# A change to a kernel

A Trainium2 kernel in raw Bass. Each change is traced through the code before it is run; then its result is given, and at the end why.

## The inputs

From the reference program:

~~~python
D_MODEL = 1024
BATCH = 1
SEQ = 256
DEPTH = 1
MIX_WIDTH = 512
N_BRANCH = 4
MLA_HEADS = 8
QK_NOPE = 64
QK_ROPE = 32
V_HEAD = 64
Q_LORA = 384
KV_LORA = 256
ROPE_THETA = 10000.0
Q_BLOCK = 128
POOL_WINDOWS = (2, 4, 8, 16)
POOL_GROUP = MIX_WIDTH // 4
SSD_HEADS = 8
SSD_HEADDIM = 64
SSD_GROUPS = 2
SSD_STATE = 64
SSD_CHUNK = 128
CONV_WIDTH = 4
SSD_XBC = SSD_HEADS * SSD_HEADDIM + 2 * SSD_GROUPS * SSD_STATE
LRU_BLOCKS = 8
LRU_BLOCK = MIX_WIDTH // LRU_BLOCKS
LRU_C = 8.0
D_FF = 4 * D_MODEL
PLE_DIM = 256
EPS = 1e-6
SPLIT_SIZES = (Q_LORA, KV_LORA, QK_ROPE,
               MIX_WIDTH,
               MIX_WIDTH, SSD_XBC, SSD_HEADS,
               MIX_WIDTH, MIX_WIDTH,
               N_BRANCH * D_MODEL)
IN_COLS = sum(SPLIT_SIZES)
DEPTH_2 = 2
HEAD_DIM = 64
N_HEADS = D_MODEL // HEAD_DIM
ATTN_WIDTH = N_HEADS * HEAD_DIM
ATTN_SCALE = HEAD_DIM ** -0.5
N_MIXERS = 4
ROW_CHUNK = 128
REL_BUCKETS = 32
REL_MAX_DIST = 2048
SB_CLIP = 60.0
NSA_KV_HEADS = 4
def setup_inputs(seed=0):
    out = dict(first_inputs(seed))
    for name, value in second_inputs(seed + 1).items():
        if name != "x":
            out[name + "_2"] = value
    return out
def setup_inputs(seed=0):
    import zlib
    import numpy as np
    out = dict(_drawn_inputs(seed))
    spreads = {}
    factors = {'q_norm': 8.0,
     'kv_norm': 2.879,
     'lru_b_a': 60.42,
     'lru_b_i': 30.833,
     'g_ple': 4.548,
     'rel_table_2': 6.982,
     'ln2_g_2': 8.77,
     'ln2_b_2': 11.67,
     'ssd_conv_b': 4.332}
    for name, (base, spread) in spreads.items():
        noise = np.random.default_rng([zlib.crc32(name.encode()), seed]).standard_normal(out[name].shape)
        drawn = base * np.exp(spread * noise) if base else spread * noise
        out[name] = jnp.asarray(drawn.astype(out[name].dtype))
    for name, factor in factors.items():
        out[name] = (out[name] * factor).astype(out[name].dtype)
    return out
~~~

## The kernel

This version passes the check below. Parts that the changes do not touch are left out, as marked.

~~~python
from contextlib import ExitStack
import numpy as np
import concourse.bass as bass
from concourse import mybir
F32 = mybir.dt.float32
BF16 = mybir.dt.bfloat16
F16 = mybir.dt.float16
I32 = mybir.dt.int32
ALU = mybir.AluOpType
ACT = mybir.ActivationFunctionType
AX = mybir.AxisListType
P = 128
S = 256
T = S // P
D = 1024
KD = D // P
MIX = 512
KM = MIX // P
# ... lines 19 to 29 left out
H2 = 16
# ... lines 31 to 34 left out
NEG = -1e30
W_POW, A_POW = 2.0 ** 8, 2.0 ** 3
SUM_POW = W_POW * A_POW
H_POW = 4.0
RING = 6
HALF = 2048
HIS = 4
FF0, DIL0, DOUT0, MOE0, SBI0, SBO0, MOE1 = 24, 43, 61, 63, 87, 93, 95
# ... lines 43 to 45 left out
def half_shapes(n):
# ... lines 47 to 52 left out
    cols = {0: 384, 1: 296, 4: 384, 6: 384}.get(n, 512)
# ... lines 54 to 70 left out
def constants():
# ... lines 72 to 97 left out
    relmask = np.where(rel, f(0), f(NEG)).astype(f)
# ... lines 99 to 103 left out
def build(nc, a, out):
    ctx = ExitStack()
    with ctx:
        sems = {}
        def sig(name):
            if name not in sems:
                sems[name] = ctx.enter_context(nc.semaphore(name))
            return sems[name]
        def sb(name, shape, dt=F32):
            return ctx.enter_context(nc.sbuf_tensor(name, shape, dt))
        w_ring = sb("w_ring", [P, RING, HALF])
        w_hi = sb("w_hi", [P, HIS, HALF // 2])
        x_tok = sb("x_tok", [P, T, D])
        x_norm = sb("x_norm", [P, T, D])
# ... lines 118 to 124 left out
        lru_w = sb("lru_w", [P, 2, KM, P])
        pool_w = sb("pool_w", [P, KM, P])
        ARENA = 24640
        arena = sb("arena", [P, ARENA])
        ps = ctx.enter_context(nc.psum_tensor("ps", [P, 8, 512], F32))
        ident, flip = mats[:, 0, :], mats[:, 1, :]
# ... lines 131 to 161 left out
        gbw = ln_gb[:, :, :].rearrange("p a n -> p (a n)")
# ... lines 163 to 197 left out
        pT = hilo(u_om[:, T * DE:2 * T * DE])
        pos_i = sb("pos_i", [P, T], I32)
# ... lines 200 to 210 stand in the diff
        a_head = sb("a_head", [P, MH])
        zc_mask = sb("zc_mask", [P, S])
        hid_hi, hid_lo = (half(u).rearrange("p (k s) -> p k s", s=S) for u in (arena[:, 0:4096], arena[:, 4096:8192]))
        hid_tmp = [arena[:, o:o + 1024] for o in (8192, 9216)]
        actw = actT[:, :, :].rearrange("p k s -> p (k s)")
        act16 = hilo(actw)
# ... lines 217 to 232 left out
        u_q2 = take(3 * KD * S)
        q2T = u_q2.rearrange("p (g c s) -> p g c s", g=3, c=KD)
        k2T = take(3 * KD * S).rearrange("p (g c s) -> p g c s", g=3, c=KD)
# ... lines 236 to 247 stand in the diff
        onehot = eT_dil[0:32, 16:400]
        sb_sets = tuple(arena[:, o:o + 768].rearrange("p (h s) -> p h s", h=2)
# ... lines 250 to 262 left out
        rel_dram = nc.dram_tensor("rel_rows_dram", [H2, 384], F32, kind="Internal").ap()
        block = ctx.enter_context(nc.Block())
        EVAC, _n = [], {"A": 0, "D": 0}
# ... lines 266 to 271 stand in the diff
        def staged(i, *stages):
            for stage, behind in stages:
                if 0 <= i - behind < H2 // 2:
                    stage(i - behind)
# ... lines 276 to 278 left out
        def _(sp):
# ... lines 280 to 282 left out
            def place_free(h, later=0):
                if h >= RING:
                    sp.wait_ge(sig("w_used"), h - RING + 1 + later)
            def halves(n, w, c0):
                k0 = 0
                for h in (2 * n, 2 * n + 1):
                    kn, c = HSHAPE[h]
                    place_free(h)
                    sp.dma_start(place(h), w[:, k0:k0 + kn, c0:c0 + c]).then_inc(sig(f"w_landed{h % RING}"), 16)
                    k0 += kn
            def latent(n):
                for h in (2 * n, 2 * n + 1):
                    k = slice(4 * (h % 2), 4 * (h % 2) + 4)
                    dst = place(h)
                    sp.dma_start(dst[:, :, 0:288], w_in[:, k, C_KV:C_KV + 288]).then_inc(sig(f"w_landed{h % RING}"), 16)
                    sp.dma_start(dst[:, :, 288:296], w_in[:, k, C_DT:C_DT + 8]).then_inc(sig(f"w_landed{h % RING}"), 16)
            sp.dma_start(x_norm[:, :, :], a["x"].rearrange("o (t p) d -> (o p) t d", p=P)).then_inc(sig("ld_x"), 16)
# ... lines 300 to 309 left out
            sp.dma_start(pool_w[:, :, :], a["w_pool"].rearrange("o g c d -> (o c) g d")).then_inc(sig("ld_pool"), 16)
# ... lines 311 to 341 left out
            sp.dma_start(relmask, a["c_relmask"].rearrange("p (g s) -> p g s", g=3)).then_inc(sig("ld_rel"), 16)
# ... lines 343 to 357 left out
            def dil_group(g):
                for s in range(6):
                    for i in range(2):
                        h = 2 * (DIL0 + s) + i
                        place_free(h, g * 12)
                        sp.dma_start(place(h), w[:, 4 * i:4 * i + 4, bass.ds(g * 3 * D + 512 * s, 512)])\
                            .then_inc(sig(f"w_landed{h % RING}"), 16)
            with sp.Fori(0, 3) as g:
                dil_group(g)
            def gb(m):
# ... lines 368 to 374 stand in the diff
                wg = a["exp_w_gate_2"][layer].rearrange("e (k p) n -> p e k n", p=P)
                wu = a["exp_w_up_2"][layer].rearrange("e (k p) n -> p e k n", p=P)
                wd = a["exp_w_down_2"][layer].rearrange("e (k p) n -> p e k n", p=P)
                def gate_up(j, b):
                    for i in range(2):
                        h = 2 * (n0 + b) + i
                        place_free(h, j * 6)
                        dst = place(h).rearrange("p (o k) n -> p o k n", o=1)
                        for c, w in ((slice(0, DE), wg), (slice(DE, 2 * DE), wu)):
                            sp.dma_start(dst[:, :, :, c], w[:, bass.ds(2 * j + b, 1), 4 * i:4 * i + 4, :])\
                                .then_inc(sig(f"w_landed{h % RING}"), 16)
                def down(j):
                    for i in range(2):
                        h = 2 * (n0 + 2) + i
                        place_free(h, j * 6)
                        sp.dma_start(place(h).rearrange("p (o k) n -> p o k n", o=1), wd[:, bass.ds(2 * j + i, 1), :, :])\
                            .then_inc(sig(f"w_landed{h % RING}"), 16)
                gate_up(0, 0)
                if gains is not None:
                    gb(gains)
                gate_up(0, 1)
                down(0)
                with sp.Fori(1, NE // 2) as j:
                    gate_up(j, 0)
                    gate_up(j, 1)
                    down(j)
# ... lines 401 to 420 left out
        def _(pool):
# ... lines 422 to 440 left out
            def full(norm, bias):
                pool.wait_ge(sig("xn0_ready"), norm)
                pool.wait_ge(sig("xn1_ready"), norm)
                for t in range(T):
                    ins = pool.tensor_tensor(x_tok[:, t, :], x_norm[:, t, :], ln_gb[:, 0, :], ALU.mult)
                if bias:
                    pool.drain()
                    for t in range(T):
                        ins = pool.tensor_tensor(x_tok[:, t, :], x_tok[:, t, :], ln_gb[:, 1, :], ALU.add)
                ins.then_inc(sig("x_full"), 1)
            pool.wait_ge(sig("ld_gb"), 16)
            full(5, False)
            pool.wait_ge(sig("bias_h"), 1)
# ... lines 454 to 468 stand in the diff
        @block.tensor
        def _(pe):
            def weights(h, later=0):
                pe.wait_ge(sig("w_lo"), h + 1 + later)
                return operands(h)
            def transposes(i, src, chunks, sem_name, first_bank=4):
                for k in range(chunks):
                    for t in range(T):
                        o = (k % 2) * 256 + t * P
                        ins = pe.transpose(ps[:, first_bank + k // 2, o:o + P], src[:, t, k * P:(k + 1) * P], ident)
# ... lines 479 to 485 stand in the diff
                    pe.wait_ge(sig("xp_dve"), 4 * i)
                if before is not None:
                    idle_turns(12, before)
                for t in range(T):
                    pe.wait_ge(sig(f"xn{t}_ready"), i + 1)
                    for k in range(KD):
                        o = (k % 2) * 256 + t * P
                        ins = pe.transpose(ps[:, 4 + k // 2, o:o + P], x_norm[:, t, k * P:(k + 1) * P], ident)
                        if t == T - 1:
                            ins.then_inc(sig("xp_pe"), 1)
            def act_ready(i, b):
                if i is not None:
                    pe.wait_ge(sig("xp_dve"), 4 * i + 2 + 2 * b)
            def gemm_tok(n, bank, cols, turn=None, first=False, aT=act16, later=0, ready=act_ready):
                for b in range(2):
                    ready(turn, b)
                    w_h, w_l = weights(2 * n + b, later)
                    for t in range(T):
                        hi, lo = slice(t * P, (t + 1) * P), slice(S + t * P, S + (t + 1) * P)
                        for k in range(4):
                            kk = 4 * b + k
                            for i, (u, v) in enumerate(((hi, w_h), (hi, w_l), (lo, w_h))):
                                ins = pe.matmul(ps[:, bank + t, 0:cols], aT[:, kk, u], v[:, k, :], start=(kk + i == 0),
                                                stop=(kk == KD - 1 and i == 2), skip_group_check=True)
                        if first and b and t == 0:
                            ins.then_inc(sig("first_tile"), 1)
                    ins.then_inc(sig("w_used"), 1)
            def gemm_T(n, bank, chunks, between=None):
                for b in range(2):
                    w_h, w_l = weights(2 * n + b)
                    for c in range(chunks):
                        o, cols = (c % 2) * S, slice(c * P, (c + 1) * P)
                        for k in range(4):
                            kk = 4 * b + k
                            for i, (v, u) in enumerate(((w_h, 0), (w_h, S), (w_l, 0))):
                                ins = pe.matmul(ps[:, bank + c // 2, o:o + S], v[:, k, cols], act16[:, kk, u:u + S],
                                                start=(kk + i + c % 2 == 0), stop=(kk == KD - 1 and i == 2),
                                                skip_group_check=True)
# ... lines 524 to 532 left out
            pe.transpose(ps[:, 0, 0:NPROW], prow[0:NPROW, 0:P], ident[0:NPROW, 0:NPROW]).then_inc(sig("params_T"), 1)
# ... lines 534 to 564 left out
            for b, k0, kn in ((0, 0, 2), (1, 2, 1)):
                w_h, w_l = weights(10 + b)
                for t in range(T):
                    hi, lo = slice(t * P, (t + 1) * P), slice(S + t * P, S + (t + 1) * P)
                    for h in range(2):
                        c = slice(h * 384, (h + 1) * 384)
                        for k in range(kn):
                            for i, (u, v) in enumerate(((hi, w_h), (hi, w_l), (lo, w_h))):
                                ins = pe.matmul(ps[:, 4 + 2 * t + h, 0:384], cT[:, k0 + k, u], v[:, k, c],
                                                start=(k0 + k + i == 0), stop=(k0 + k == 2 and i == 2),
                                                skip_group_check=True)
# ... lines 576 to 747 left out
            def split_T(n, aT, bank, ready, later=0):
                for b in range(2):
                    ready(b)
                    w_h, w_l = weights(2 * n + b, later)
                    for c in range(4):
                        for k in range(4):
                            kk = 4 * b + k
                            cols = slice(c * P, (c + 1) * P)
                            pe.matmul(ps[:, bank + c, :], w_h[:, k, cols], aT[:, kk, :], start=(kk == 0), stop=False,
                                      skip_group_check=True)
# ... lines 758 to 769 left out
            for i in range(8):
# ... lines 771 to 785 left out
                if i == 0:
                    pe.wait_ge(sig("ff1_out"), 8)
                    pe.wait_ge(sig("ld_rel"), 48)
                    pe.matmul(ps[0:H2, 5, 0:384], rel_tab, onehot, start=True, stop=True).then_inc(sig("rel_pe"), 1)
# ... lines 790 to 807 left out
            def qkv(n0, g, base, aT, ready):
                for s in range(6):
# ... lines 810 to 812 left out
                    else:
                        gemm_tok(n0 + s, (s % 2) * 4, 512, None, False, aT, g * 12)
            pe.wait_ge(sig("ple_gate"), 3)
            act_transposes(4)
            idle_turns(4, 0)
# ... lines 818 to 876 stand in the diff
                idle_turns(4, 0)
                pe.wait_ge(sig("xp_act"), 4 * turn + 4)
                pe.wait_ge(sig("xp_dve"), 4 * turn + 4)
# ... lines 880 to 904 left out
                def down(b, j, last=False):
                    pe.wait_ge(sig("moe_hT"), NE * layer + 1 + b + j * 2)
                    w_h, w_l = weights(2 * (n0 + 2) + b, j * 6)
                    for t in range(T):
                        for f in range(2):
                            c = slice(f * S + t * P, f * S + (t + 1) * P)
                            for u, v in ((hT_hi, w_h), (hT_hi, w_l), (hT_lo, w_h)):
                                for h in range(2):
                                    ins = pe.matmul(ps[:, 2 * t + h, :], u[:, b, c], v[:, f, h * 512:(h + 1) * 512],
                                                    start=False, stop=(last and f == 1 and u is hT_lo),
                                                    skip_group_check=True)
# ... lines 916 to 927 left out
                    down(1, j, last)
                pe.wait_ge(sig("aT_lo"), 4 * layer + 1)
# ... lines 930 to 943 stand in the diff
            def sb_scores(m):
                if m >= 2:
                    pe.wait_ge(sig("sb_zc"), m - 1)
                for j in range(2):
                    r, b = slice(64 * j, 64 * j + 64), 2 * (m % 2) + j
# ... lines 949 to 951 left out
            def sb_r(m):
# ... lines 953 to 955 left out
                for j in range(2):
                    pe.matmul(ps[:, 4 + j, 0:384], low, sb_l[m][:, j, :], start=True, stop=False,
                              skip_group_check=True)
                    ins = pe.matmul(ps[:, 4 + j, P:S], ones, sb_l[m][:, j, S:384], start=False, stop=True,
                                    skip_group_check=True)
# ... lines 961 to 972 left out
            for i in range(H2 // 2 + 6):
                if 1 <= i < 4:
                    idle_turns((8, 12, 8)[i - 1], 7)
                staged(i, (sb_pv, 6), (sb_scores, -1), (sb_r, 3))
            def sb_o_ready(_, b):
# ... lines 978 to 984 stand in the diff
                for k in (2 * b, 2 * b + 1):
                    dst, src = actT[:, k, :], ps[:, 4 + b, (k % 2) * S:(k % 2) * S + S]
                    if norm is None:
                        ins = copy(dst, src, pcols(gains, k) if gains else 1.0)
                    else:
                        c = NPROW + 16 * norm + k
                        ins = copy(dst, src, pcol[:, c:c + 1], pcol[:, c + 8:c + 9])
                    ins.then_inc(sig(done), 1)
        @block.scalar
        def _(act):
            def copy(dst, src, scale=1.0, bias=None):
                if bias is not None:
                    return act.activation(dst, src, ACT.Identity, scale=scale, bias=bias)
                return act.activation(dst, src, ACT.Copy, scale=scale)
            def hi(h, used=0, turns=0):
                kn, c = HSHAPE[h]
                act.wait_ge(sig(f"w_landed{h % RING}"), LANDED[h] + turns)
                if hi_free(h) > 0:
                    act.wait_ge(sig("w_used"), hi_free(h) + used)
                copy(hi16(h)[:, 0:kn * c], w_ring[:, h % RING, 0:kn * c], W_POW).then_inc(sig("w_hi"), 1)
# ... lines 1005 to 1009 left out
            def turned_high(i, gains):
                for k in range(KD):
                    if k % 2 == 0:
                        act.wait_ge(sig("xp_pe"), KD * i + k + 2)
                    ins = copy(act16[:, k, 0:S], ps[:, 4 + k // 2, (k % 2) * S:(k % 2) * S + S],
                               pcols(gains, k) if gains else A_POW)
                    if k % 2:
                        ins.then_inc(sig("xp_act"), 1)
# ... lines 1018 to 1020 left out
            copy(x_norm[:, 1, :], x_norm[:, 1, :], rstd[:, 1:2]).then_inc(sig("xn1_ready"), 1)
# ... lines 1022 to 1032 left out
            copy(cq, bank_pair(0, 384), 1.0 / SUM_POW).then_inc(sig("out_by_act"), 1)
# ... lines 1034 to 1036 left out
            copy(up, bank_pair(2, 512), 1.0 / SUM_POW).then_inc(sig("out_by_act"), 1)
# ... lines 1038 to 1089 left out
            def mla_exp(h):
# ... lines 1091 to 1093 left out
                act.activation(probs[:, P:384], probs[:, P:384], ACT.Exp, bias=mx[:, 1:2],
                               accum_out=den[:, d + 1:d + 2]).then_inc(sig("mla_exp"), 1)
# ... lines 1096 to 1102 left out
            def lru_sigmoid(i):
                act.wait_ge(sig("lru_pe"), i + 1)
                dst, bias = ((lru_r, "lru_b_a"), (lru_i, "lru_b_i"))[i]
                for c in range(KM):
                    ins = act.activation(dst[:, c, :], ps[:, 6 + c // 2, (c % 2) * S:(c % 2) * S + S], ACT.Sigmoid,
                                         bias=pcols(bias, c))
# ... lines 1109 to 1166 left out
            copy(bias_h, rel_spread[:, :, ::-1]).then_inc(sig("bias_h"), 1)
# ... lines 1168 to 1171 left out
            act.activation(x_norm[:, :, 0:512], ps[:, 4:6, :], ACT.Sigmoid, scale=1.0 / SUM_POW).then_inc(sig("ple_gate"), 1)
# ... lines 1173 to 1185 left out
            def qkv(n0, g, last, unsplit):
                for s in range(6):
                    act.wait_ge(sig("w_used"), 2 * (n0 + s + 1) + g * 12)
                    if s < 4:
                        d = (q2T, k2T)[s // 2][:, bass.ds(g, 1), 4 * (s % 2):4 * (s % 2) + 4, :]
                        copy(d.rearrange("p o c s -> p (o c) s"), banks(s)[1], (0.125 if s < 2 else 1.0) / SUM_POW)\
                            .then_inc(sig("qkv_low"), 1)
                    for h in (2 * (n0 + s) + 5, 2 * (n0 + s) + 6):
                        if not last or h + 12 * g < unsplit:
                            hi(h, g * 12, g * 32)
# ... lines 1196 to 1217 stand in the diff
                    hi(h, j * 6, j * LAND_BY[h])
                def next_split(b, j, last):
                    for h in (2 * b, 2 * b + 1):
                        if not last:
                            split(6 + h, j)
                        elif layer == 0:
                            hi(2 * SBI0 + h)
                for h in range(4):
                    split(h)
                turned(act, copy, turn, None, "xp_act", 0, 2 * layer)
                act.wait_ge(sig("xp_dve"), 4 * turn + 4)
                act.drain()
                for t in range(T):
                    copy(aT_hi[:, :, t * P:(t + 1) * P], actT[:, :, t * P:(t + 1) * P], A_POW).then_inc(sig("aT_hi"), 1)
                act.wait_ge(sig("logits"), layer + 1)
                act.activation(score, ps[:, 0, 0:T * NE], ACT.Exp, scale=-1.0).then_inc(sig("router_exp"), 1)
                def silu(b, j):
                    act.wait_ge(sig("w_used"), 2 * (n0 + b + 1) + j * 6)
                    act.activation(e_silu[:, b, :, :], ps[:, 4 + 2 * b:6 + 2 * b, 0:DE], ACT.Silu, scale=1.0 / SUM_POW)\
                        .then_inc(sig("moe_silu"), 1)
                def h_high(b, j):
                    act.wait_ge(sig("moe_hT_pe"), NE * layer + 1 + b + j * 2)
                    copy(hT_hi[:, b, :], ps[:, 4 + 2 * b, :]).then_inc(sig("moe_hT_hi"), 1)
                def pair(j, last):
                    silu(0, j)
                    split(4, j)
                    split(5, j)
                    h_high(0, j)
                    next_split(0, j, last)
                    silu(1, j)
                    h_high(1, j)
                    if not last:
                        next_split(1, j, last)
# ... lines 1251 to 1260 stand in the diff
            for h in (2, 3, 4):
                hi(2 * SBI0 + h)
            qkv(SBI0, 0, True, 2 * MOE1 - 1)
            def sb_exp(m):
                act.wait_ge(sig("sb_d"), m + 1)
                act.activation(sb_z[m], sb_z[m], ACT.Exp).then_inc(sig("sb_exp"), 1)
            def sb_high(m):
                act.wait_ge(sig("sb_pv"), m + 1)
                copy(act16[:, m, 0:S], ps[:, 6 + m % 2, 0:S], A_POW).then_inc(sig("sb_hi"), 1)
            for g in range(H2 // 4 + 2):
# ... lines 1271 to 1280 left out
                for m in new:
                    act.activation(sb_l[m], sb_l[m], ACT.Ln, bias=1.0).then_inc(sig("sb_ln"), 1)
# ... lines 1283 to 1289 stand in the diff
                if bias is not None:
                    return dve.tensor_scalar(dst, src, scale, bias, ALU.mult, ALU.add)
                return dve.tensor_scalar(dst, src, scale, None, ALU.mult)
            def lo(h, more=0):
                kn, c = HSHAPE[h]
                dve.wait_ge(sig("w_hi"), h + 1 + more)
                dve.scalar_tensor_tensor(out=lo16(h)[:, 0:kn * c], in0=w_ring[:, h % RING, 0:kn * c], scalar=W_POW,
                                         in1=hi16(h)[:, 0:kn * c], op0=ALU.mult, op1=ALU.subtract)\
                    .then_inc(sig("w_lo"), 1)
# ... lines 1299 to 1306 left out
            def turned_low(i, gains, pairs=range(KD // 2)):
                for m in pairs:
                    dve.wait_ge(sig("xp_act"), 4 * i + m + 1)
                    for k in (2 * m, 2 * m + 1):
                        ins = remainder(act16, k, 4 + m, pcols(gains, k) if gains else A_POW)
                    ins.then_inc(sig("xp_dve"), 1)
# ... lines 1313 to 1322 stand in the diff
                for t in range(T):
                    dve.tensor_tensor_reduce(junk[:, t, 0:cols], src[:, t, :], src[:, t, :], 1.0, 0.0, ALU.mult, ALU.add,
# ... lines 1325 to 1329 left out
            def scale_tile(n, t, mean=None):
# ... lines 1331 to 1336 left out
                ins.then_inc(sig(f"xn{t}_ready"), 1)
# ... lines 1338 to 1352 left out
            mean_square(x_norm, D, 0, junk).then_inc(sig("ms_ready"), 1)
            dve.wait_ge(sig("rstd_ready"), 1)
            scaled(x_norm[:, 0, :], x_norm[:, 0, :], rstd[:, 0:1]).then_inc(sig("xn0_ready"), 1)
# ... lines 1356 to 1698 left out
            def embedded(t, h):
                ts = slice(0, T) if t is None else slice(t, t + 1)
                xn, xt = (v[:, ts, 512 * h:512 * h + 512] for v in (x_norm, x_tok))
# ... lines 1702 to 1716 left out
            for _ in range(2):
                dve.engine_nop().then_inc(sig("qkv_out"), 1)
# ... lines 1719 to 1737 left out
                        if not last or h + 12 * g < unsplit:
                            lo(h, g * 12)
# ... lines 1740 to 1785 stand in the diff
                                         in1=ln_gb[:, 0, :], op0=ALU.subtract, op1=ALU.mult)
                dve.drain()
# ... lines 1788 to 1792 left out
            def layer_norm(m):
# ... lines 1794 to 1801 left out
                if not after_experts:
                    dve.wait_ge(sig("w_used"), 2 * (DOUT0, SBO0)[m // 2] + 2)
# ... lines 1804 to 1834 left out
            def experts(layer, n0, turn):
                turned(dve, scaled, turn, None, "xp_dve", 1, 2 * layer)
                dve.wait_ge(sig("xp_act"), 4 * turn + 4)
                dve.drain()
                for t in range(T):
                    c = slice(t * P, (t + 1) * P)
                    dve.wait_ge(sig("aT_hi"), 4 * layer + t + 1)
                    dve.scalar_tensor_tensor(out=aT_lo[:, :, c], in0=actT[:, :, c], scalar=A_POW, in1=aT_hi[:, :, c],
                                             op0=ALU.mult, op1=ALU.subtract).then_inc(sig("aT_lo"), 1)
# ... lines 1844 to 1906 left out
            def split(n0, r, j=0):
                lo(2 * n0 + r, j * 6)
# ... lines 1909 to 1918 stand in the diff
                dve.wait_ge(sig("aT_hi"), 3 + i)
                dve.scalar_tensor_tensor(out=sbq16[:, k, S:2 * S], in0=actT[:, k, :], scalar=A_POW,
                                         in1=sbq16[:, k, 0:S], op0=ALU.mult, op1=ALU.subtract)\
# ... lines 1922 to 1936 left out
            def sb_rest(m):
                dve.wait_ge(sig("sb_r"), m + 1)
                dve.tensor_tensor(sb_z[m], sb_z[m], ps[:, 4:6, 0:384], ALU.subtract).then_inc(sig("sb_d"), 1)
            def sb_low(m):
                dve.wait_ge(sig("sb_hi"), m + 1)
                dve.scalar_tensor_tensor(out=act16[:, m, S:2 * S], in0=ps[:, 6 + m % 2, 0:S], scalar=A_POW,
                                         in1=act16[:, m, 0:S], op0=ALU.mult, op1=ALU.subtract).then_inc(sig("sb_lo"), 1)
            for i in range(H2 // 2 + 7):
                staged(i, (sb_clip, 0), (sb_sp, 3), (sb_rest, 4), (sb_ln_in, 0), (sb_low, 7))
                if i == 8:
                    lo(2 * MOE1 - 1)
# ... lines 1948 to 1954 stand in the diff
              "rel_table_2", "router_w_2", "ln1_g_2", "ln1_b_2", "ln2_g_2", "ln2_b_2",
              "exp_w_gate_2", "exp_w_up_2", "exp_w_down_2", "dil_w_in_2", "dil_w_out_2", "sb_w_in_2",
# ... lines 1957 to 1977 left out
~~~

## The check

Each version is built for the chip and then run in the instruction-level simulator with its race detector on. The run must end, and the outputs must be finite and agree with the reference within bounds. A version can fail by a data race, a semaphore race, a deadlock, NaN or inf, wrong values, a read of memory that it has not written, or a refusal by the build. The simulator fills memory that was never written with NaN and refuses most reads of bytes that still belong to an earlier tile.

## Change 1, to the kernel above

~~~diff
--- before.py
+++ after.py
@@ -200,11 +200,11 @@
         router_w = sb("router_w", [P, KD, NE])
         bn_part = sb("bn_part", [P, T, 2, 6])
         bn_mv = sb("bn_mv", [P, T, 2])
-        mx4 = sb("mx4", [P, 4])
+        mx8 = sb("mx8", [P, 8])
         ms_part = sb("ms_part", [P, 2, T])
         pos_f = sb("pos_f", [P, T])
-        zero16 = sb("zero16", [P, 640], BF16)
-        den = sb("den", [P, 8])
+        zero16 = sb("zero16", [P, 512], BF16)
+        den = sb("den", [P, 16])
         sp_v, sp_a, sp_e = (sb(f"softplus_{n}", [P, 20]) for n in "vae")
         decays = sb("decays", [P, 8])
         decay8, neg_decay8 = decays[:, 0:4], decays[:, 4:8]
@@ -236,12 +236,19 @@
         v2 = take(3 * T * D).rearrange("p (g t n) -> p g t n", g=3, t=T)
         bias_h = take(H2 * S).rearrange("p (h s) -> p h s", h=H2)
         relmask = take(3 * S).rearrange("p (g s) -> p g s", g=3)
-        bm = gbw[:, 0:2 * 3 * S].rearrange("p (b g s) -> p b g s", b=2, g=3)
         eT_dil = take(1152)
-        e_two = ((actw[:, 0:384], actw[:, 384:1152]), (gbw[:, 1536:1920], actw[:, 1152:1920]))
-        eT_two = ((eT_dil[:, 0:384], eT_dil[:, 384:1152]),
-                  (pool_w[:, :, :].rearrange("p g n -> p (g n)")[:, 0:384],
-                   lru_w[:, :, :, :].rearrange("p i c n -> p (i c n)")[:, 0:768]))
+        xnw = x_norm[:, :, :].rearrange("p t n -> p (t n)")
+        lruw = lru_w[:, :, :, :].rearrange("p i c n -> p (i c n)")
+        poolw = pool_w[:, :, :].rearrange("p g n -> p (g n)")
+        DP = 2 * DOUT0 % RING
+        ring_back = [w_ring[:, DP + i, HALF // 2:HALF] for i in range(3)]
+        dil_e0 = ((xnw[:, 1536:1920], gbw[:, 1536:1920]), (eT_dil[:, 768:1152], poolw[:, 0:384]),
+                  (ring_back[2][:, 0:384], ring_back[2][:, 384:768]))
+        dil_e1 = ((xnw[:, 0:768], xnw[:, 768:1536]), (eT_dil[:, 0:768], lruw[:, 0:768]),
+                  (ring_back[0][:, 0:768], ring_back[1][:, 0:768]))
+        bm = [gbw[:, 768 * b:768 * b + 768].rearrange("p (g s) -> p g s", g=3) for b in range(2)]
+        bm.append(w_ring[:, DP:DP + 3, HALF - S:HALF])
+        dil_o = lruw[:, 768:1024]
         rel_row = eT_dil[0:H2, 400:784]
         rel_tab = eT_dil[0:32, 0:H2]
         rel_spread = v2.rearrange("p g t n -> p (g t n)")[:, 0:H2 * S].rearrange("p (h s) -> p h s", h=H2)
@@ -266,6 +273,9 @@
         for e in "ADAADDAD" + "A" * 8:
             _n[e] += 1
             EVAC.append((sig("out_by_act" if e == "A" else "out_by_dve"), _n[e]))
+        def dil_turned(m, i):
+            eng, n = (("act", 1), ("dve", 1), ("act", 2), ("dve", 2), ("dve", 3), ("act", 3))[i]
+            return sig("dil_eT_" + eng), 3 * m + n
         w_in = a["w_in"].rearrange("o (k p) n -> (o p) k n", p=P)
         def norm_count(n, t):
             return 3 + T * (n - 3) + t + 1
@@ -368,7 +378,7 @@
                 layer, name = m // 2, ("ln1", "ln2")[m % 2]
                 sp.wait_ge(sig("x_full"), m + 1)
                 if m == 0:
-                    sp.wait_ge(sig("dil_pT_pe"), H2)
+                    sp.wait_ge(sig("dil_pv"), KD)
                 sp.dma_start(ln_gb[:, 0, :], bcast(a[name + "_g_2"], D, layer * D)).then_inc(sig("ld_gb"), 16)
                 sp.dma_start(ln_gb[:, 1, :], bcast(a[name + "_b_2"], D, layer * D)).then_inc(sig("ld_gb"), 16)
             def experts(layer, n0, gains=None):
@@ -454,15 +464,17 @@
             pool.wait_ge(sig("ld_rel"), 16 * 3)
             pool.drain()
             for h in range(H2):
-                if h >= 2:
-                    pool.wait_ge(sig("dil_max"), h - 1)
-                pool.tensor_tensor(bm[:, h % 2, :, :], relmask, bias_h[:, h:h + 1, :].broadcast_to([P, 3, S]), ALU.add)\
+                if h == 2:
+                    pool.wait_ge(sig("w_lo"), 2 * DOUT0 + 3)
+                if h >= 3:
+                    pool.wait_ge(sig("dil_max"), 3 * ((h - 3) // 2) + 3)
+                pool.tensor_tensor(bm[h % 3], relmask, bias_h[:, h:h + 1, :].broadcast_to([P, 3, S]), ALU.add)\
                     .then_inc(sig("bm"), 1)
             for m in range(4):
                 rsqrt_tiles(6 + m)
                 if m < 3:
                     pool.wait_ge(sig("ld_gb"), 16 + 32 * (m + 1))
-                    full((7, 8, 9)[m], True)
+                    full((6, 7, 8)[m], True)
         def pcols(name, i):
             c = PROW[name] + i
             return pcol[:, c:c + 1]
@@ -479,7 +491,7 @@
                     ins.then_inc(sig(sem_name), 1)
             def idle_turns(n, bank):
                 for _ in range(n):
-                    pe.matmul(ps[:, bank, :], zero16[:, 0:P], zero16[:, P:640], start=True, stop=True)
+                    pe.matmul(ps[:, bank, :], zero16[:, 0:P], zero16[:, :], start=True, stop=True)
             def act_transposes(i, before=None):
                 if i:
                     pe.wait_ge(sig("xp_act"), 4 * i)
@@ -818,59 +830,80 @@
             with pe.Fori(0, 3) as g:
                 qkv(DIL0, g, 0, act16, lambda b: act_ready(4, b))
             pe.wait_ge(sig("qkv_out"), 20)
-            def dil_scores(h):
-                if h:
-                    pe.wait_ge(sig("dil_max"), h)
-                c, r = h // 2, slice(64 * (h % 2), 64 * (h % 2) + 64)
+            def dil_late(m):
+                if m:
+                    pe.wait_ge(sig("dil_max"), 3 * m - 1)
+                for j, g in ((0, 2), (1, 1), (0, 0), (1, 2), (0, 1), (1, 0)):
+                    r, o = slice(64 * j, 64 * j + 64), 768 * j + S * g
+                    if (j, g) == (1, 0):
+                        pe.wait_ge(sig("dil_shared"), m + 1)
+                    ins = pe.matmul(ps[:, 2 + o // 512, o % 512:o % 512 + S], q2T[r, g, m, P:S], k2T[r, g, m, :],
+                                    start=True, stop=True)
+                    if (j, g) == (0, 2):
+                        ins.then_inc(sig("dil_shared"), 1)
+                ins.then_inc(sig("dil_late"), 1)
+            def dil_early(m):
+                if m:
+                    pe.wait_ge(sig("dil_max"), 3 * m)
                 for g in range(3):
-                    pe.matmul(ps[:, 0, g * P:(g + 1) * P], q2T[r, g, c, 0:P], k2T[r, g, c, 0:P], start=True, stop=True)
-                for g in range(3):
-                    o = (g % 2) * S
-                    ins = pe.matmul(ps[:, 1 + g // 2, o:o + S], q2T[r, g, c, P:S], k2T[r, g, c, :], start=True, stop=True)
-                ins.then_inc(sig("dil_scores"), 1)
-            def dil_turn(h):
-                pe.wait_ge(sig("dil_exp"), h + 1)
-                if h == 0:
-                    pe.wait_ge(sig("xp_act"), 20)
-                else:
-                    pe.wait_ge(sig("dil_pT_act"), h)
-                    pe.wait_ge(sig("dil_pT_dve"), h)
-                for j in range(9):
-                    b, o = (3, j * P) if j < 3 else (4 + (j - 3) // 4, ((j - 3) % 4) * P)
-                    e = e_two[h % 2][0][:, j * P:(j + 1) * P] if j < 3 else e_two[h % 2][1][:, (j - 3) * P:(j - 2) * P]
-                    ins = pe.transpose(ps[:, b, o:o + P], e, ident)
-                ins.then_inc(sig("dil_pT_pe"), 1)
-            def dil_out(h):
-                eT0, eT1 = eT_two[h % 2]
-                pe.wait_ge(sig("dil_pT_act"), h + 1)
-                pe.wait_ge(sig("dil_pT_dve"), h + 1)
-                if h >= 2:
-                    pe.wait_ge(sig("dil_o"), h - 1)
-                cols = slice(64 * h, 64 * h + 64)
-                for g in range(3):
-                    pe.matmul(ps[:, 6 + h % 2, 0:64], eT0[:, g * P:(g + 1) * P], v2[:, g, 0, cols],
-                              start=(g == 0), stop=(g == 2))
+                    for j in range(2):
+                        r = slice(64 * j, 64 * j + 64)
+                        ins = pe.matmul(ps[:, j, g * P:(g + 1) * P], q2T[r, g, m, 0:P], k2T[r, g, m, 0:P],
+                                        start=True, stop=True)
+                ins.then_inc(sig("dil_early"), 1)
+            def dil_turn(m, i):
+                j, r = i // 3, i % 3
+                pe.wait_ge(sig("dil_exp"), 4 * m + 1 + j + (2 if r == 0 else 0))
+                if i >= 2:
+                    pe.wait_ge(*dil_turned(m, i - 2))
+                elif m:
+                    pe.wait_ge(*dil_turned(m - 1, i + 4))
+                e = dil_e0[m % 3][j] if r == 0 else dil_e1[m % 3][j][:, 384 * (r - 1):384 * r]
+                for k in range(3):
+                    ins = pe.transpose(ps[:, 5 + i % 2, k * P:(k + 1) * P], e[:, k * P:(k + 1) * P], ident)
+                ins.then_inc(sig("dil_turn"), 1)
+            def heads(m):
+                return [(j, slice(64 * j, 64 * j + 64), slice(64 * (2 * m + j), 64 * (2 * m + j) + 64)) for j in range(2)]
+            def dil_spread(m):
+                pe.wait_ge(sig("dil_den"), m + 1)
+                if m:
+                    pe.wait_ge(sig("dil_rc"), m)
+                if m >= 2:
+                    pe.wait_ge(sig("dil_o"), m - 1)
+                for t in range(T):
+                    for j, r, _ in heads(m):
+                        c = 8 * (m % 2) + 4 + (2 if t == 0 else 0) + j
+                        ins = pe.matmul(ps[r, 7, S + t * P:S + (t + 1) * P], den[:, c:c + 1].broadcast_to([P, 64]), ident,
+                                        start=(t == 0), stop=(t == 1), skip_group_check=True)
+                ins.then_inc(sig("dil_r"), 1)
+            def dil_pv(m):
+                pe.wait_ge(sig("dil_rc"), m + 1)
+                pe.wait_ge(*dil_turned(m, 4))
+                pe.wait_ge(*dil_turned(m, 5))
+                if m:
+                    pe.wait_ge(sig("dil_o"), m)
                 for g in range(3):
                     for kt in range(2):
-                        o = g * S + kt * P
-                        ins = pe.matmul(ps[:, 6 + h % 2, 64:128], eT1[:, o:o + P], v2[:, g, kt, cols],
-                                        start=(g + kt == 0), stop=(g + kt == 3))
+                        for j, r, c in heads(m):
+                            o = g * S + kt * P
+                            pe.matmul(ps[r, 7, P:S], v2[:, g, kt, c], dil_e1[m % 3][j][:, o:o + P],
+                                      start=(g + kt == 0), stop=(g + kt == 3), skip_group_check=True)
+                    for j, r, c in heads(m):
+                        ins = pe.matmul(ps[r, 7, 0:P], v2[:, g, 0, c], dil_e0[m % 3][j][:, g * P:(g + 1) * P],
+                                        start=False, stop=(g == 2), skip_group_check=True)
                 ins.then_inc(sig("dil_pv"), 1)
-            dil_scores(0)
-            for h in range(H2):
-                if h < 2:
+            for i in range(KD + 2):
+                if i < 2:
                     idle_turns(8, 7)
-                if h + 1 < H2:
-                    dil_scores(h + 1)
-                if h < 2:
+                staged(i, (dil_late, 0))
+                if i < 2:
                     idle_turns(6, 7)
-                dil_turn(h)
-                if h:
-                    dil_out(h - 1)
-            dil_out(H2 - 1)
-            act_transposes(5, 0)
-            idle_turns(4, 0)
-            gemm_tok(DOUT0, 0, 512, 5)
+                staged(i, (lambda m: dil_turn(m, 5), 2), (lambda m: dil_turn(m, 0), 1), (dil_early, 0),
+                       (lambda m: dil_turn(m, 1), 1), (lambda m: dil_turn(m, 2), 1), (dil_spread, 1), (dil_pv, 2),
+                       (lambda m: dil_turn(m, 3), 1), (lambda m: dil_turn(m, 4), 1))
+            def dil_o_ready(_, b):
+                pe.wait_ge(sig("dil_lo"), KD // 2 * (b + 1))
+            gemm_tok(DOUT0, 0, 512, ready=dil_o_ready)
             gemm_tok(DOUT0 + 1, 2, 512, None, True)
             def experts(layer, n0, turn):
                 act_transposes(turn, 4)
@@ -930,14 +963,14 @@
                 gate_up(0, 0, 0)
                 pe.wait_ge(sig("router_exp"), layer + 1)
                 for b in range(4):
-                    pe.matmul(ps[:, b, :], zero16[:, 0:P], zero16[:, P:640], start=True, stop=False,
+                    pe.matmul(ps[:, b, :], zero16[:, 0:P], zero16[:, :], start=True, stop=False,
                               skip_group_check=True)
                 pe.wait_ge(sig("aT_lo"), 4 * layer + 2)
                 with pe.Fori(0, NE // 2 - 1) as j:
                     pair(j, False)
                 pair(NE // 2 - 1, True)
-            experts(0, MOE0, 6)
-            act_transposes(7, 4)
+            experts(0, MOE0, 5)
+            act_transposes(6, 4)
             idle_turns(8, 0)
             qkv(SBI0, 0, 18, sbq16, lambda b: pe.wait_ge(sig("aT_lo"), 3 + b))
             pe.wait_ge(sig("qkv_out"), 26)
@@ -978,7 +1011,7 @@
                 pe.wait_ge(sig("sb_lo"), KD // 2 * (b + 1))
             gemm_tok(SBO0, 0, 512, ready=sb_o_ready)
             gemm_tok(SBO0 + 1, 2, 512, None, True)
-            experts(1, MOE1, 8)
+            experts(1, MOE1, 7)
         def turned(eng, copy, i, gains, done, first, norm=None):
             for b in range(first, KD // 2, 2):
                 eng.wait_ge(sig("xp_pe"), KD * i + 2 * b + 2)
@@ -1196,22 +1229,30 @@
             with act.Fori(0, 2) as g:
                 qkv(DIL0, g, False, 0)
             qkv(DIL0, 2, True, 2 * MOE0 - 1)
-            def dil_exp(h):
-                act.wait_ge(sig("dil_max"), h + 1)
-                d = 2 * (h % 2)
-                (e0, e1), m = e_two[h % 2], mx4[:, d:d + 2]
-                act.activation(e0, e0, ACT.Exp, bias=m[:, 0:1], accum_out=den[:, d:d + 1])
-                act.activation(e1, e1, ACT.Exp, bias=m[:, 1:2], accum_out=den[:, d + 1:d + 2])\
-                    .then_inc(sig("dil_exp"), 1)
-            dil_exp(0)
-            for h in range(H2):
-                if h + 1 < H2:
-                    dil_exp(h + 1)
-                act.wait_ge(sig("dil_pT_pe"), h + 1)
-                copy(eT_two[h % 2][0], ps[:, 3, 0:384]).then_inc(sig("dil_pT_act"), 1)
-                if h == 3:
+            def dil_exp(m, t, j):
+                act.wait_ge(sig("dil_max"), 3 * m + (3 if t == 0 else 1 + j))
+                e, c = (dil_e0, dil_e1)[t][m % 3][j], (2 if t == 0 else 0) + j
+                act.activation(e, e, ACT.Exp, bias=mx8[:, 4 * (m % 2) + c:4 * (m % 2) + c + 1],
+                               accum_out=den[:, 8 * (m % 2) + c:8 * (m % 2) + c + 1]).then_inc(sig("dil_exp"), 1)
+            def dil_back(m, i):
+                act.wait_ge(sig("dil_turn"), 6 * m + i + 1)
+                j, r = i // 3, i % 3
+                e = dil_e0[m % 3][j] if r == 0 else dil_e1[m % 3][j][:, 384 * (r - 1):384 * r]
+                copy(e, ps[:, 5 + i % 2, 0:384]).then_inc(sig("dil_eT_act"), 1)
+            def dil_spread(m):
+                act.wait_ge(sig("dil_r"), m + 1)
+                if m:
+                    act.wait_ge(sig("dil_lo"), m)
+                copy(dil_o, ps[:, 7, S:2 * S]).then_inc(sig("dil_rc"), 1)
+            def dil_high(m):
+                act.wait_ge(sig("dil_o"), m + 1)
+                copy(act16[:, m, 0:S], dil_o, A_POW).then_inc(sig("dil_hi"), 1)
+            for i in range(KD + 2):
+                staged(i, (dil_spread, 2), (lambda m: dil_exp(m, 1, 0), 0), (lambda m: dil_back(m, 2), 1),
+                       (lambda m: dil_exp(m, 1, 1), 0), (lambda m: dil_exp(m, 0, 0), 0), (lambda m: dil_exp(m, 0, 1), 0),
+                       (dil_high, 2), (lambda m: dil_back(m, 5), 1), (lambda m: dil_back(m, 0), 0))
+                if i == KD:
                     hi(2 * MOE0 - 1)
-            turned_high(5, None)
             def experts(layer, n0, turn):
                 def split(r, j=0):
                     h = 2 * n0 + r
@@ -1251,10 +1292,9 @@
                 with act.Fori(0, NE // 2 - 1) as j:
                     pair(j, False)
                 pair(NE // 2 - 1, True)
-            act.wait_ge(sig("dil_pv"), H2)
-            experts(0, MOE0, 6)
-            turned(act, copy, 7, None, "xp_act", 0, 1)
-            act.wait_ge(sig("xp_dve"), 4 * 7 + 4)
+            experts(0, MOE0, 5)
+            turned(act, copy, 6, None, "xp_act", 0, 1)
+            act.wait_ge(sig("xp_dve"), 4 * 6 + 4)
             act.drain()
             for k in (0, KD // 2):
                 copy(sbq16[:, k:k + 4, 0:S], actT[:, k:k + 4, :], A_POW).then_inc(sig("aT_hi"), 1)
@@ -1283,7 +1323,7 @@
                 if g == 2:
                     hi(2 * MOE1 - 1)
             sb_high(H2 // 2 - 1)
-            experts(1, MOE1, 8)
+            experts(1, MOE1, 7)
         @block.vector
         def _(dve):
             def scaled(dst, src, scale, bias=None):
@@ -1313,10 +1353,6 @@
             def banks(s):
                 v = ps[:, 4 * (s % 2):4 * (s % 2) + 4, :]
                 return v[:, :, 0:S], v[:, :, S:2 * S]
-            def both_tiles():
-                dve.drain()
-                for t in range(T):
-                    dve.engine_nop().then_inc(sig(f"xn{t}_ready"), 1)
             def bank_pair(g, cols, o=0):
                 return ps[:, (g % 2) * 2:(g % 2) * 2 + 2, o:o + cols]
             def mean_square(src, cols, i, junk):
@@ -1740,46 +1776,54 @@
             with dve.Fori(0, 2) as g:
                 qkv(DIL0, g, False, 0)
             qkv(DIL0, 2, True, 2 * MOE0 - 1)
-            def dil_max(h):
-                dve.wait_ge(sig("dil_scores"), h + 1)
+            def dil_sum(m, t, j):
+                h, c = 2 * m + j, 4 * (m % 2) + (2 if t == 0 else 0) + j
                 dve.wait_ge(sig("bm"), h + 1)
-                if h >= 2:
-                    dve.wait_ge(sig("dil_pT_pe"), h - 1)
-                (e0, e1), m = e_two[h % 2], mx4[:, 2 * (h % 2):2 * (h % 2) + 2]
-                dve.tensor_tensor_reduce(e0.rearrange("p (g s) -> p g s", g=3),
-                                         ps[:, 0, 0:384].rearrange("p (g s) -> p g s", g=3), bm[:, h % 2, :, P:S],
-                                         1.0, -3e38, ALU.add, ALU.max, m[:, 0:1])
-                dve.tensor_tensor_reduce(e1, ps[:, 1:3, :].rearrange("p b n -> p (b n)")[:, 0:768],
-                                         bm[:, h % 2, :, :].rearrange("p g s -> p (g s)"),
-                                         1.0, -3e38, ALU.add, ALU.max, m[:, 1:2])
-                dve.drain()
-                dve.tensor_scalar(m, m, -1.0, None, ALU.mult).then_inc(sig("dil_max"), 1)
-            def dil_o(h):
-                d = 2 * (h % 2)
-                dve.wait_ge(sig("dil_pv"), h + 1)
-                for t in range(T):
-                    ins = scaled(x_norm[:, t, 64 * h:64 * h + 64], ps[:, 6 + h % 2, 64 * t:64 * t + 64],
-                                 den[:, 4 + d + t:5 + d + t])
-                ins.then_inc(sig("dil_o"), 1)
+                if t:
+                    late = ps[:, 2:5, :].rearrange("p b n -> p (b n)")[:, 768 * j:768 * j + 768]
+                    dve.tensor_tensor_reduce(dil_e1[m % 3][j].rearrange("p (g s) -> p g s", g=3),
+                                             late.rearrange("p (g s) -> p g s", g=3), bm[h % 3], 1.0, -3e38, ALU.add,
+                                             ALU.max, mx8[:, c:c + 1])
+                else:
+                    dve.tensor_tensor_reduce(dil_e0[m % 3][j].rearrange("p (g s) -> p g s", g=3),
+                                             ps[:, j, 0:384].rearrange("p (g s) -> p g s", g=3), bm[h % 3][:, :, P:S],
+                                             1.0, -3e38, ALU.add, ALU.max, mx8[:, c:c + 1])
+                return c
+            def dil_negated(c, n):
+                dve.drain()
+                dve.tensor_scalar(mx8[:, c:c + n], mx8[:, c:c + n], -1.0, None, ALU.mult).then_inc(sig("dil_max"), 1)
+            def dil_max_late(m, j):
+                dve.wait_ge(sig("dil_late"), m + 1)
+                dil_negated(dil_sum(m, 1, j), 1)
+            def dil_max_early(m):
+                dve.wait_ge(sig("dil_early"), m + 1)
+                c = dil_sum(m, 0, 0)
+                dil_sum(m, 0, 1)
+                dil_negated(c, 2)
+            def dil_back(m, i):
+                dve.wait_ge(sig("dil_turn"), 6 * m + i + 1)
+                j, r = i // 3, i % 3
+                e = dil_e0[m % 3][j] if r == 0 else dil_e1[m % 3][j][:, 384 * (r - 1):384 * r]
+                dve.tensor_copy(e, ps[:, 5 + i % 2, 0:384]).then_inc(sig("dil_eT_dve"), 1)
+            def dil_den(m):
+                dve.wait_ge(sig("dil_exp"), 4 * m + 4)
+                d = 8 * (m % 2)
+                dve.reciprocal(den[:, d + 4:d + 8], den[:, d:d + 4]).then_inc(sig("dil_den"), 1)
+            def dil_scaled(m):
+                dve.wait_ge(sig("dil_rc"), m + 1)
+                dve.wait_ge(sig("dil_pv"), m + 1)
+                dve.tensor_tensor(dil_o, ps[:, 7, 0:S], dil_o, ALU.mult).then_inc(sig("dil_o"), 1)
+            def dil_low(m):
+                dve.wait_ge(sig("dil_hi"), m + 1)
+                dve.scalar_tensor_tensor(out=act16[:, m, S:2 * S], in0=dil_o, scalar=A_POW, in1=act16[:, m, 0:S],
+                                         op0=ALU.mult, op1=ALU.subtract).then_inc(sig("dil_lo"), 1)
             dve.wait_ge(sig("x_full"), 1)
-            dil_max(0)
-            for h in range(H2):
-                if h + 1 < H2:
-                    dil_max(h + 1)
-                dve.wait_ge(sig("dil_pT_pe"), h + 1)
-                dve.tensor_copy(eT_two[h % 2][1], ps[:, 4:6, :].rearrange("p b n -> p (b n)")[:, 0:768])\
-                    .then_inc(sig("dil_pT_dve"), 1)
-                d = 2 * (h % 2)
-                dve.drain()
-                dve.reciprocal(den[:, 4 + d:6 + d], den[:, d:d + 2])
-                if h:
-                    dil_o(h - 1)
-                if h == 3:
+            for i in range(KD + 2):
+                staged(i, (lambda m: dil_max_late(m, 0), 0), (dil_den, 1), (lambda m: dil_max_late(m, 1), 0),
+                       (lambda m: dil_back(m, 1), 1), (dil_max_early, 0),
+                       (dil_scaled, 2), (lambda m: dil_back(m, 3), 1), (lambda m: dil_back(m, 4), 1), (dil_low, 2))
+                if i == KD:
                     lo(2 * MOE0 - 1)
-            dve.drain()
-            dil_o(H2 - 1)
-            both_tiles()
-            turned_low(5, None)
             def last_tile(t):
                 dve.wait_ge(sig("ld_gb"), 16 + 32 * 4)
                 dve.scalar_tensor_tensor(out=x_norm[:, t, :], in0=x_tok[:, t, :], scalar=bn_mv[:, t, 0:1],
@@ -1909,10 +1953,10 @@
             split(MOE0, 0)
             split(MOE0, 1)
             layer_norm(0)
-            experts(0, MOE0, 6)
+            experts(0, MOE0, 5)
             layer_norm(1)
-            turned(dve, scaled, 7, None, "xp_dve", 1, 1)
-            dve.wait_ge(sig("xp_act"), 4 * 7 + 4)
+            turned(dve, scaled, 6, None, "xp_dve", 1, 1)
+            dve.wait_ge(sig("xp_act"), 4 * 6 + 4)
             dve.drain()
             for i in range(2):
                 k = slice(4 * i, 4 * i + 4)
@@ -1948,7 +1992,7 @@
             split(MOE1, 0)
             split(MOE1, 1)
             layer_norm(2)
-            experts(1, MOE1, 8)
+            experts(1, MOE1, 7)
             layer_norm(3)
 _SHAPES_IN = ("x", "p", "positions", "w_in", "w_uq", "w_ukv", "w_pool", "g_final",
               "lru_w_a", "lru_w_i", "w_branch", "w_out", "w_ff1", "w_ff2", "w_ple_gate", "w_ple",
~~~

### Trace

1. Hunks in order.
   - Allocations: `mx4`→`mx8`, `zero16` 640→512, `den` 8→16.
   - Views: three sets `dil_e0`/`dil_e1` over x_norm, gbw, eT_dil, pool_w, lru_w and ring slots; `bm` is now three buffers; new `dil_o`.
   - Helper `dil_turned`. SP `gb(0)` waits `dil_pv`≥8. Pool has new `bm` waits and `full` counts 6, 7, 8. `idle_turns` operand changes.
   - PE: pairs of heads, banks 0-1 early, 2-4 late, 5-6 transposes, 7 spread and PV; act16 feeds DOUT0 directly; turns 6, 7, 8 become 5, 6, 7.
   - ACT and DVE: matching stages; `both_tiles`, turn 5 and ACT's `dil_pv` wait are removed.

2. Space. mx8 +16 B, den +32 B, zero16 −256 B per partition. It shrinks.

3. Ring aliasing. DP = 122 % 6 = 2, so `ring_back` is floats 1024:2048 of slots 2, 3, 4, which hold h = 122, 123, 124 of DOUT0. Is that weight data still live? `lo` reads `w_ring[:, slot, 0:kn*c]` (2048 floats) and writes `lo16(h)`, 2048 half-width values. The definition of `lo16` is left out. If it lies in the slot it must be the front half, since writing at float 1024 would overwrite unread inputs; if elsewhere, the slot is dead after `lo`. Either way the back half is free after `lo`. DVE's last qkv splits h+24 < 125, so through 124, before the loop. Pool's first use of `bm[2]` (h=2) waits `w_lo` ≥ 125, exactly lo(124). Used columns: e buffers 1024:1792, `bm[2]` 1792:2048, disjoint. Refill h=128 waits `w_used` ≥ 123, which comes from DOUT0's gemm after PE's pv(7). Closed.

4. Other aliases. xnw 0:1920 is written by DVE after `x_full` ≥ 1, when Pool has read x_norm; PE's transposes of turn 4 finished before. gbw 0:1536 is bm[0], bm[1] and gbw 1536:1920 is an e0; SP overwrites it only after `dil_pv` ≥ 8, which follows all DVE sums and PE reads. lru_w 0:768 and 768:1024 (`dil_o`) are disjoint. eT_dil held rel tables; `bm` follows `bias_h`, and DVE waits on `bm`. Closed.

5. Bank 3 and row tiles. Late offsets: j=0 gives 0, 256, 512; j=1 gives 768, 1024, 1280. Bank 3 holds (0,2) from rows 0-63 and (1,0) from rows 64-127. The Trainium skill's PSUM page says different row tiles must not write one bank at once. `pe.wait_ge(sig("dil_shared"), m + 1)` waits for the completion of (0,2) before (1,0). Banks 2 and 4 each have one row tile, as do early banks 0 and 1. Each `start=True` clears bits, not data, so the neighbours survive. Reuse: late(m) waits `dil_max` ≥ 3m−1, both late sums of m−1; early(m) waits 3m. Closed.

6. Bank 7. PE order is spread(m+1), then pv(m). Spread's t=0 starts clear bits per quadrant pair; t=1 overwrites. pv's first matmul per j starts in P:S, which clears 0:P too, so its `start=False` matmuls overwrite at g=0 and add after. Does pv(m)'s start harm the unread spread(m+1) data in S:2S? The PSUM page says only bits are cleared. Does ACT read spread(m+1) while pv(m) writes? ACT's `dil_spread(m+1)` waits `dil_lo` ≥ m+1, after scaled(m), after pv(m). DVE's scaled(m) reads 0:S; for m up to 5 the next PE write is spread(m+2), which waits `dil_o` ≥ m+1, and for m = 6 it is pv(7), which waits 7. ACT's copy also follows that read. Idle matmuls on bank 7 stop at i=1 before spread(0). No overlap of engines.

7. Transposes. Banks alternate 5, 6; turn i waits `dil_turned(m, i-2)`, and i=0, 1 wait (m−1, 4 or 5). ACT's order is (0,0); (0,2), (0,5), (1,0): counts 1, 2, 3, 4, matching 3m+n. DVE's is 1, 3, 4. PE's `dil_turn` order: (0,0)…(0,4) at i=1, (0,5) first at i=2, then (1,0), so 6m+i+1 holds. Backs write each block in place after PE read it. pv waits both last counts, so all six backs are done.

8. Exp counts. ACT order (1,0), (1,1), (0,0), (0,1) gives 4m+1..4m+4; PE waits 4m+1+j for late and 4m+3+j for early. `dil_max` is 3m+1, 3m+2 for late, 3m+3 for early; `dil_exp` waits the same. mx8 and den halves return at m+2; DVE's `dil_den(m)` has waited `dil_exp` 4m+4 at i=m+1 before late(m+2). e buffers return at m+3, after `dil_scaled(m)` saw pv(m) at i=m+2.

9. Pool. h=3, 4 wait 3; h=5, 6 wait 6. late(1, j=1) needs head 3, available after early(0); late(2, j=1) needs head 5, available after early(1). No cycle.

10. Deadlock, middle trip i=m.
   - PE: late(m), turn5(m−2), turn0(m−1), early(m), turns 1 and 2, spread(m−1), pv(m−2), turns 3 and 4.
   - spread(m−1) needs den(m−1), which DVE gives after late0(m), and ACT's spread(m−2), first in ACT's trip.
   - turn2 needs ACT's back(m−1,0) from its trip m−1; turn3 needs DVE's back 1, placed before early(m); turn4 needs ACT's back 2, after exp of late(m, 0).
   - ACT's back(m−1,5) and back(m,0) need PE's trip m+1, whose late(m+1) needs only `dil_max` 3m+2, and whose turn5 and turn0 need DVE's backs 3 and 4 of trip m. DVE's scaled(m−2) before them needs pv(m−2), already on PE's trip m; low(m−2) needs ACT's high(m−2), placed before back 5.
   - At i=8 DVE's lo(125) waits hi(125), after ACT's back(7,5), after PE's turn(7,5), which needs back(7,3) ahead of the lo. No cycle. The last trip's pv(7) needs ACT's spread(7), which needs low(6), done at i=8.

11. `dil_o`: ACT writes spread(m) after `dil_lo` ≥ m; DVE multiplies after `dil_rc`; ACT's high waits `dil_o`; DVE's low waits `dil_hi`. Every crossing has a wait.

12. Values. Spread: den column broadcast over 64 times identity gives 1/den per query; early uses offset 2, matching the exp columns. pv: lhsT is v2 [key, 64], rhs [key, query], columns 0:P early, P:S late. Heads 2m, 2m+1 fill rows of chunk m, so act16[:, m] is the transposed chunk that `gemm_tok` wants; it waits `dil_lo` 4 and 8. The stationary step-0 operand stays in one partition with partitions on dim 0, so it is not barred by the skill.

13. xn counts drop by one: layer norms reach 6, 7, 8; `full` waits 6, 7, 8 and experts turns 5 and 7, sb turn 6 all match i+1. The xp waits 4·i and 8·i stay consecutive. ACT's removed `dil_pv` wait is covered by high(7) waiting `dil_o` 8. Before gemm banks 0-3 are rewritten, pv(7)'s waits cover the DVE sums. Hidden uses of `mx4`, hidden counts and the fill of zero16 are left out.

14. Nothing found. The riskiest access is ACT's late read of bank 7 beside pv, closed by `act.wait_ge(sig("dil_lo"), m)`; next is the ring's back half, closed by `w_lo` 125. The forecast is a pass, with some doubt for the left-out lines.

Verdict before the run: it passes the check (chance of passing: 84 in 100).

### Result

The version passed the check.

## Why change 1 passed

A near version failed with a data race:

~~~text
PsumBankConflict: PSUM bank conflict (core 0): PE WRITE(ps) and the earlier Activation READ(ps) both use PSUM bank 7, partitions 0-31, and nothing orders them: the earlier instruction is Activation instruction #352 and engine PE is only synchronized with Activation instructions through #350.
Prior Instruction I-6950 : ACT Activation wait:S[dil_lo]>=7 out=[dt.float32@lru_w_set+768:[[1024, 128], [1, 256]]] in=[dt.float32@ps_set+3840:[[4096, 128], [1, 256]], 0, 1, 0] func=ActivationFunctionType.Copy  update:S[dil_rc]++1
[cut]
~~~

From that version to this one:

~~~diff
--- before.py
+++ after.py
@@ -869,4 +869,6 @@
                 if m:
                     pe.wait_ge(sig("dil_rc"), m)
+                if m >= 2:
+                    pe.wait_ge(sig("dil_o"), m - 1)
                 for t in range(T):
                     for j, r, _ in heads(m):
@@ -876,4 +878,5 @@
                 ins.then_inc(sig("dil_r"), 1)
             def dil_pv(m):
+                pe.wait_ge(sig("dil_rc"), m + 1)
                 pe.wait_ge(*dil_turned(m, 4))
                 pe.wait_ge(*dil_turned(m, 5))
~~~

The weakest spot is PSUM bank 7 in the last trip. ACT copies `ps[:, 7, S:2 * S]` for pair m, and `dil_pv(m)` writes `ps[r, 7, 0:S]` in the same bank and partitions. For m of 0 to 6, PE issues `dil_spread(m + 1)` just before `dil_pv(m)`, and its `dil_rc` wait already covers ACT's copy of pair m. For m = 7 there is no spread(8). Only `pe.wait_ge(sig("dil_rc"), m + 1)` in `dil_pv`, here 8, orders the copy before the write.

The near version lacks that line. It also lacks the `dil_o` wait in `dil_spread`, but that one waits on DVE and asks only for 6 at m = 7, so it does not order ACT's copy of pair 7. Its message names ACT's read after `dil_lo` >= 7, which is spread(7). The PE write is cut off but is likely the first matmul of pv(7). PE's synchronization through #350 fits `dil_turned(7, 5)`: after back(7, 5) come `hi(2 * MOE0 - 1)` and then the copy, #352 (likely numbering).

The deciding rule comes from the PSUM page and the message: two engines must not touch one bank and quadrant at once, even at different columns. On a chip that would raise a collision or spoil data (not run).

The trace in hindsight. The forecast was right. Step 10 quotes the deciding dependence, "pv(7) needs ACT's spread(7)", but only as a deadlock check. Step 6 tests ACT's copy of spread(m+1) against pv(m), not the copy of spread(m) against pv(m). Step 14 is false in "closed by `act.wait_ge(sig("dil_lo"), m)`": that orders the copy of pair m after pv(m-1) only. The near version has this wait, at 7, and still conflicts; the `dil_rc` wait, 8 at m = 7, closes it. The pass settles, for the simulator, the doubts in steps 3 and 13 about `lo16`, hidden counts and the fill of `zero16`, which rested on left-out lines.

To carry over. When a software-pipelined loop shares one PSUM bank between engines, check the last trip by itself: a wait inherited from the next item's stage disappears there, so, unless another wait already covers the reader, the writer needs its own wait on it.
